# Hybrid block: RWKV recurrence, gated convolution, memory attention, output projection

A Trainium2 kernel in Tile, and a series of changes to it. Each change is traced through the code, then its result is given.

The kernel normalises 1024 tokens of width 1024, streams weight tiles from DRAM, and forms each dense product from three matmuls over high and low parts of the fp32 operands. The recurrent branch works in chunks of 64 tokens: `g_prep` builds the chunk operands, `g_sub` solves the triangular systems, and `g_pre` with `g_chain` carries the state `s0` through the chunks and fills `Y`. Python generators interleave these jobs with dense jobs in code order, and `mix` sets the pace by the step counts. PSUM is eight one-bank slots: two each for tags `d`, `g` and `ry`, one each for `tr` and `sas`. Tile derives the semaphores and the slot releases from the accesses to each tile.

## The inputs

The reference program's inputs, by name, type and shape:

~~~text
x: float32 [1, 1024, 1024]
mem: float32 [1, 256, 1024]
g_norm: float32 [1, 1024]
w_in: float32 [1, 1024, 12416]
mu_shift: float32 [1, 3200]
w0: float32 [1, 1024]
w_decay_up: float32 [1, 64, 1024]
a0: float32 [1, 1024]
w_aaa_up: float32 [1, 64, 1024]
k_k: float32 [1, 1024]
k_a: float32 [1, 1024]
r_k: float32 [1, 16, 64]
gn_g: float32 [1, 1024]
gn_b: float32 [1, 1024]
w_proj_rwkv: float32 [1, 1024, 1024]
w_vres_down: float32 [0, 1024, 32]
mu_vres: float32 [0, 32]
v0: float32 [0, 1024]
w_vres_up: float32 [0, 32, 1024]
b_glu: float32 [1, 2048]
w_dw: float32 [1, 31, 1024]
b_dw: float32 [1, 1024]
ln_g: float32 [1, 1024]
ln_b: float32 [1, 1024]
w_proj_conv: float32 [1, 1024, 1024]
b_proj_conv: float32 [1, 1024]
g_mem_norm: float32 [1, 1024]
w_mem_kv: float32 [1, 1024, 2048]
w_proj_mem: float32 [1, 1024, 1024]
w_out: float32 [1, 1024, 1024]
g_final: float32 [1024]
~~~

## The kernel

This version passes the check below. Parts that the changes do not touch are left out, as marked.

~~~python
from contextlib import ExitStack
import numpy as np
import concourse.bass as bass
import concourse.tile as tile
from concourse import mybir
from concourse.masks import make_identity
from concourse._compat import with_exitstack
F32 = mybir.dt.float32
F32R = mybir.dt.float32r
AF = mybir.ActivationFunctionType
ALU = mybir.AluOpType
AX = mybir.AxisListType
PSUM = bass.MemoryType.PSUM
DRAM = bass.MemoryType.DRAM
P = 128
D = 1024
S = 1024
M = 256
KT = D // P
HS = 512
C = 64
CPH = HS // C
NG = 4
SUBW = 3
GNW = 1
CHN = 23
NR = 32 // NG
NCH = S // C
RMS_EPS = 1e-6
LN_EPS = 1e-5
GN_EPS = 64e-5
PAIR_EVERY = 34.0
TAP = 1.4
LOS = (13, 14, 15, 16, 17)
LNS = 1.4
# ... lines 36 to 38 left out
DECAY_C = float(np.exp(-0.5))
T_R, T_K, T_V, T_LO, T_RG = 0, 8, 16, 24, 25
T_GA, T_GB, T_CG, T_Q, T_MG, T_M0 = 33, 41, 49, 57, 65, 73
T_PR, T_PC, T_PM, T_KM, T_VM, T_WO = 97, 105, 113, 121, 129, 137
N_WT = 145
VCOLS = {}
# ... lines 45 to 50 left out
N_VEC = _n
@with_exitstack
def hybrid_kernel(ctx: ExitStack, tc: tile.TileContext, x: bass.AP, mem: bass.AP, wt: bass.AP,
                  vecs: bass.AP, wup: bass.AP, gfin: bass.AP, out: bass.AP):
    nc = tc.nc
    act, dve, pool, pe = nc.scalar, nc.vector, nc.gpsimd, nc.tensor
    const = ctx.enter_context(tc.tile_pool(name="const", bufs=1))
    wp = ctx.enter_context(tc.tile_pool(name="wp", bufs=2))
    ps = ctx.enter_context(tc.tile_pool(name="ps", bufs=1, space=PSUM))
    dram = ctx.enter_context(tc.tile_pool(name="dram", bufs=1, space=DRAM))
    def bank(tag, bufs=1):
        return ps.tile([P, HS], F32, name=tag, tag=tag, bufs=bufs)
    ident = const.tile([P, P], F32, name="ident")
    make_identity(nc, ident)
    vec = const.tile([P, N_VEC], F32, name="vec")
    nc.scalar.dma_start(out=vec, in_=vecs)
    def vcol(name, j):
        o, w = VCOLS[name]
        return vec[:, o + j:o + j + 1]
    def vall(name):
        o, w = VCOLS[name]
        return vec[:, o:o + w]
    def derived(name, src, mul, add):
        w = src.shape[1]
        t = const.tile([P, w], F32, name=name)
        dve.tensor_scalar(out=t, in0=src, scalar1=mul, scalar2=add, op0=ALU.mult, op1=ALU.add)
        return t
# ... lines 78 to 89 left out
    nhalf = const.tile([P, 8], F32, name="nhalf")
    dve.memset(nhalf, -0.5)
    def rsqrt(out_ap, in_ap, mul, add):
        pool.tensor_scalar(out=out_ap, in0=in_ap, scalar1=mul, scalar2=add, op0=ALU.mult, op1=ALU.add)
        p0 = in_ap.shape[0]
        n = in_ap.shape[1]
        base = 0 if p0 == P else P - p0
        pool.tensor_tensor(out=out_ap, in0=out_ap, in1=nhalf[base:P, 0:n], op=ALU.pow)
    def split_sb(src, hi, lo, scale=None, eng=None):
        if scale is None:
            act.copy(hi, src)
            (eng or dve).tensor_tensor(out=lo, in0=src, in1=hi.bitcast(F32), op=ALU.subtract)
        else:
            act.activation(hi, src, AF.Copy, scale=scale)
            dve.scalar_tensor_tensor(out=lo, in0=src, scalar=scale, in1=hi.bitcast(F32),
                                     op0=ALU.mult, op1=ALU.subtract)
    class Stream:
        def __init__(self, order, pl, raw=1, parts=2):
            self.order, self.n_dma, self.n_split, self.n_use = order, 0, 0, 0
            self.pl, self.bufs = pl, (raw, parts)
            self.raw, self.parts, self.eng = {}, {}, dve
        def load(self, upto):
            while self.n_dma < min(upto, len(self.order)):
                wf = self.pl.tile([P, D], F32, name="wf", tag="wf", bufs=self.bufs[0])
                nc.sync.dma_start(out=wf, in_=wt[self.order[self.n_dma]])
                self.raw[self.n_dma] = wf
                self.n_dma += 1
        def split(self, upto):
            while self.n_split < min(upto, len(self.order)):
                self.load(self.n_split + 1)
                wh = self.pl.tile([P, D], F32R, name="wh", tag="wh", bufs=self.bufs[1])
                wl = self.pl.tile([P, D], F32R, name="wl", tag="wl", bufs=self.bufs[1])
                split_sb(self.raw.pop(self.n_split), wh, wl, eng=self.eng if self.n_split else dve)
                self.parts[self.n_split] = (wh, wl)
                self.n_split += 1
        def get(self, idx):
            n = self.n_use
            assert self.order[n] == idx, (n, idx, self.order[n])
            self.split(n + 1)
            self.n_use += 1
            self.load(n + 1 + self.bufs[0])
            return self.parts.pop(n)
        def ahead(self):
            self.split(self.n_use + 1)
            self.load(self.n_use + 1 + self.bufs[0])
# ... lines 135 to 151 left out
    def jb(name, *idx):
        return [(name, i) for i in idx]
# ... lines 154 to 171 left out
    def mm3(po, terms):
        n = 3 * len(terms)
        i = 0
        for (lh, ll, rh, rl) in terms:
            for l, r in ((lh, rh), (lh, rl), (ll, rh)):
                pe.matmul(po, lhsT=l, rhs=r, start=(i == 0), stop=(i == n - 1))
                i += 1
    o_mem_d = [dram.tile([P, S], F32, name=f"o_mem_d{j}") for j in range(KT)]
    o_rwkv_d = [dram.tile([P, S], F32, name=f"o_rwkv_d{j}") for j in range(KT)]
    y1_d = [dram.tile([P, S], F32, name=f"y1_d{j}") for j in range(KT)]
    y2_d = [dram.tile([P, S], F32, name=f"y2_d{j}") for j in range(KT)]
    cv_d = [dram.tile([P, S], F32, name=f"cv_d{j}") for j in range(KT)]
    g1_d = [dram.tile([P, S], F32, name=f"g1_d{j}") for j in range(KT)]
    g0_d = [dram.tile([P, S], F32, name=f"g0_d{j}") for j in range(KT)]
    g2_d = [dram.tile([P, S], F32, name=f"g2_d{j}") for j in range(KT)]
    sc_d = [dram.tile([P, S], F32, name=f"sc_d{j}") for j in range(KT)]
    h_stack = ExitStack()
    hp = h_stack.enter_context(tc.tile_pool(name="hp", bufs=1, side="right", reuse_waits="tile"))
    hH = hp.tile([P, KT, S], F32R, name="hH")
    hL = hp.tile([P, KT, S], F32R, name="hL")
    def g_norm(src, ntok, gname, pl, oH, oL):
# ... lines 193 to 195 left out
        for t in range(n_):
            xt_.append(pl.tile([P, D], F32, name="nxt", tag="nxt", bufs=n_))
# ... lines 198 to 201 left out
        for e in range(n_ // per):
            xs = xt_[e * per:(e + 1) * per]
            ss = pl.tile([P, 4], F32, name="nss", tag="nss", bufs=2)
            rs = pl.tile([P, 4], F32, name="nrs", tag="nrs", bufs=2)
            for t in range(per):
                xt = xs[t]
                sq = pl.tile([P, D], F32, name="nsq", tag="nsq", bufs=1)
# ... lines 209 to 213 left out
            for k in range(KT):
                tp = bank(("g", "ry")[k % 2], 2)
                for t in range(per):
                    pe.transpose(tp[:, t * P:(t + 1) * P], xs[t][:, k * P:(k + 1) * P], ident)
                sl = slice(e * n, (e + 1) * n)
                act.activation(oH[:, k, sl], tp[:, :n], AF.Copy, scale=vcol(gname, k))
# ... lines 220 to 222 left out
    def g_load_o(op, src, scale, oH, oL, dt):
        for k in range(KT):
            st = op.tile([P, S], F32, name="ost", tag="ost", bufs=1)
            nc.sync.dma_start(out=st, in_=src[k])
            act.activation(oH[:, k, :], st, AF.Copy, scale=scale)
            dve.scalar_tensor_tensor(out=oL[:, k, :], in0=st, scalar=scale, in1=oH[:, k, :].bitcast(F32),
                                     op0=ALU.mult, op1=ALU.subtract)
            yield dt
    def split_tiles(op):
        return op.tile([P, KT, S], F32R, name="oH"), op.tile([P, KT, S], F32R, name="oL")
    banks = {"n": 0, "tags": ("d",)}
    def dense_bank():
        banks["n"] += 1
        return bank(banks["tags"][banks["n"] % len(banks["tags"])], 2)
    def g_dense(idx, done, rh=None, rl=None, pre=None):
        wh, wl = stream.get(idx)
        rh, rl = (hH, hL) if rh is None else (rh, rl)
        for e in range(2):
            if pre is not None:
                pre(e)
            po = dense_bank()
            sl = slice(e * HS, (e + 1) * HS)
            n = 0
            for k in range(KT):
                ks_ = slice(k * P, (k + 1) * P)
                for l, r in ((wh, rh), (wh, rl), (wl, rh)):
                    pe.matmul(po, lhsT=l[:, ks_], rhs=r[:, k, sl], start=(n == 0), stop=(n == 3 * KT - 1))
                    n += 1
                    if n % 4 == 0 and n < 3 * KT:
                        yield
            if e == 0:
                stream.ahead()
            done(e, po)
            yield
    def seq(*gens):
        for g_ in gens:
            yield from g_
    def mix(gens, steps=60):
        live = [[g_, n, a_, b_, 0] for g_, n, a_, b_ in gens]
        for i in range(steps):
            t = (i + 1) / steps
            for it in live:
                want = (t - it[2]) / (it[3] - it[2]) * it[1]
                while it[0] is not None and it[4] < want:
                    it[4] += 1
                    if next(it[0], "end") == "end":
                        it[0] = None
        for it in live:
            if it[0] is not None:
                for _ in it[0]:
                    pass
    late = {}
    lo_gen = g_dense(T_LO, lambda e, po: late["lo"](e, po))
    with tc.tile_pool(name="prep", bufs=1, reuse_waits="tile") as pl:
        for i, _ in enumerate(g_norm(x, S, "g_norm", pl, hH, hL)):
            if i in LOS:
                next(lo_gen)
    with tc.tile_pool(name="rk", bufs=1, reuse_waits="tile") as rk:
        def so(par):
            return 0 if par else C
        def ko(par):
            return C if par else 0
        cmask = []
        for par in range(2):
            cm = rk.tile([P, P], F32, name=f"cmask{par}")
            dve.memset(cm, 1.0)
            for b in range(2):
                rows = slice(b * C, (b + 1) * C)
                for off, base in ((so(par), -1), (ko(par), 0)):
                    pool.affine_select(out=cm[rows, off:off + C], in_=cm[rows, off:off + C], pattern=[[1, C]],
                                       base=base, channel_multiplier=-1, compare_op=ALU.is_ge, fill=0.0)
            cmask.append(cm)
        rmask = rk.tile([P, HS], F32, name="rmask")
        dve.memset(rmask, 1.0)
        dve.memset(rmask.rearrange("p (c t) -> p c t", t=C)[:, :, 0:1], 0.0)
        bones = rk.tile([P, P], F32R, name="bones")
        tb = rk.tile([P, P], F32, name="tb", tag="t_x", bufs=2)
# ... lines 300 to 303 left out
        s0 = [rk.tile([P, P], F32, name=f"s0_{i}") for i in range(2)]
        for t in s0:
            dve.memset(t, 0.0)
        TT = rk.tile([P, 8, C], F32, name="TT")
        for r in (0, C):
            dve.memset(TT[r:r + 32, :, 32:C], 0.0)
        E1 = rk.tile([P, CPH, C + 1], F32, name="e1")
        dve.memset(E1[:, :, 0:1], 1.0)
        ud = [dram.tile([2, 2 * CPH, 32, 32], F32, name=f"ud{i}") for i in range(2)]
        wd = [dram.tile([2, 2 * CPH, 32, 32], F32, name=f"wd{i}") for i in range(2)]
        ssd = [dram.tile([2, 2, CPH, 32], F32, name=f"ssd{i}") for i in range(2)]
        def shift(po, e, ti, dst, lc):
            act.activation(dst, po, AF.Copy, scale=omm[:, ti:ti + 1])
            dve.scalar_tensor_tensor(out=dst[:, 1:HS], in0=po[:, 0:HS - 1], scalar=vcol("mu", ti),
                                     in1=dst[:, 1:HS], op0=ALU.mult, op1=ALU.add)
            if e == 0:
                act.activation(lc, po[:, HS - 1:HS], AF.Copy, scale=vcol("mu", ti))
            else:
                dve.tensor_tensor(out=dst[:, 0:1], in0=dst[:, 0:1], in1=lc, op=ALU.add)
        def ch(ap):
            return ap.rearrange("p (c t) -> p c t", t=C)
        def fl(ap):
            return ap.rearrange("p a t -> p (a t)")
        lox = rk.tile([P, 2, S], F32R, name="lox")
        KS, RS, VS, SG, LC = {}, {}, {}, {}, {}
        def done_lo(e, po):
            if e == 0:
                LC["lo"] = rk.tile([P, 1], F32, name="lc", tag="lc", bufs=4)
            lo = rk.tile([P, HS], F32, name="lo", tag="ks", bufs=2)
# ... lines 333 to 335 left out
            tmp = rk.tile([P, HS], F32, name="lot", tag="o", bufs=2).bitcast(F32R)
# ... lines 337 to 343 left out
        def done_shift(store, j, base, tag, bufs):
            def f(e, po):
                if e == 0:
                    LC[tag] = rk.tile([P, 1], F32, name="lc", tag="lc", bufs=4)
                t = rk.tile([P, HS], F32, name=tag, tag=tag, bufs=bufs)
                store[j, e] = t
                shift(po, e, base + j, t, LC[tag])
            return f
        def done_sg(j):
            def f(e, po):
                th = rk.tile([P, HS], F32, name="sg", tag="sg", bufs=2)
                SG[j, e] = th
                act.activation(th, po, AF.Tanh, scale=0.5)
                dve.scalar_tensor_tensor(out=th, in0=th, scalar=1.0, in1=po, op0=ALU.add, op1=ALU.mult)
            return f
        def done_m(j):
            dst = (g0_d + g1_d + g2_d)[j]
            def f(e, po):
                t = rk.tile([P, HS], F32, name="gt", tag="o", bufs=2)
                act.activation(t, po, AF.Tanh, scale=0.5)
                nc.sync.dma_start(out=dst[:, e * HS:(e + 1) * HS], in_=t)
            return f
# ... lines 366 to 378 left out
        AR, BK, GG, PCS, LORA, RKP = {}, {}, {}, {}, {}, {}
        def head_sums(po, t):
            hi = rk.tile([P, HS], F32R, name="hsh", tag="hsh", bufs=1)
            lo = rk.tile([P, HS], F32R, name="hsl", tag="hsl", bufs=1)
            split_sb(t, hi, lo)
            pe.matmul(po, lhsT=bones, rhs=hi, start=True, stop=False)
            pe.matmul(po, lhsT=bones, rhs=lo, start=False, stop=True)
        def g_prep(j, e):
            sl = slice(e * HS, (e + 1) * HS)
            un = (2 * j + e) % 2
            if e == 0:
                wu = rk.tile([P, 2, P], F32, name="wu", tag="t_x", bufs=2)
                wuH = rk.tile([P, 2, P], F32R, name="wuH", tag="wuH", bufs=1)
                wuL = rk.tile([P, 2, P], F32R, name="wuL", tag="wuL", bufs=1)
# ... lines 393 to 397 left out
            def lora(half):
                po = bank("g", 2)
                pe.matmul(po, lhsT=wuH[:, half, :], rhs=lox[:, half, sl], start=True, stop=False)
                pe.matmul(po, lhsT=wuL[:, half, :], rhs=lox[:, half, sl], start=False, stop=True)
                return po
            po = lora(0)
            lw = rk.tile([P, HS], F32, name="lw", tag="t_lw", bufs=1)
# ... lines 405 to 408 left out
            ta = rk.tile([P, HS], F32, name="ta2", tag="t_ta", bufs=1)
# ... lines 410 to 416 left out
            pc = rk.tile([P, CPH], F32, name="pc", tag="pc", bufs=3)
# ... lines 418 to 420 left out
            kk2 = rk.tile([P, HS], F32, name="kk2", tag="t_x", bufs=2)
# ... lines 422 to 425 left out
            sst = rk.tile([P, HS], F32, name="sst", tag="t_x", bufs=2)
# ... lines 427 to 429 left out
            ar = rk.tile([P, CPH, 2, C], F32, name="ar", tag="ar", bufs=3)
            bk = rk.tile([P, CPH, 2, C], F32, name="bk", tag="bk", bufs=3)
            AR[j, e], BK[j, e] = ar, bk
            def half(t, par, own):
                return t[:, par::2, (so(par) if own else ko(par)) // C, :]
            def chp(ap, par):
                return ap.rearrange("p (c t) -> p c t", t=C)[:, par::2, :]
# ... lines 437 to 440 left out
            u = rk.tile([P, HS], F32, name="u", tag="t_x", bufs=2)
# ... lines 442 to 459 left out
            g = rk.tile([P, 2, 2, 4, P], F32, name="g", tag="g", bufs=3)
# ... lines 461 to 477 left out
        def g_sub(j, e):
            un = (2 * j + e) % 2
            g = GG[j, e]
            U = rk.tile([NG * 32, 32, 32], F32, name="U", tag="U", bufs=1)
            W = rk.tile([NG * 32, NR, 32], F32, name="W", tag="W")
            rb = rk.tile([NG * 32, 32], F32, name="rb", tag="rb", bufs=2)
# ... lines 484 to 491 left out
            for q in range(NG):
                ps_ = slice(q * 32, (q + 1) * 32)
                pool.tensor_copy(fl(W[ps_])[:, q::32 + NG], rb[ps_, q::NG])
            pool.tensor_tensor(out=U, in0=U, in1=rb[:, None, :].broadcast_to([NG * 32, 32, 32]), op=ALU.mult)
            yield
            tm = rk.tile([NG * 32, max(-(-(i + 1) // NG) * (31 - i) for i in range(31))], F32, name="tm", tag="tm")
# ... lines 498 to 509 left out
            wb = rk.tile([P, 8, 32], F32, name="wb", tag="wb")
            zt = rk.tile([P, 8, 32], F32, name="zt", tag="zt")
            for par in range(2):
                r0 = so(par)
                for b in range(2):
                    rows = slice(r0 + b * 32, r0 + (b + 1) * 32)
                    nc.sync.dma_start(out=wb[rows], in_=wd[un][b, par::2].rearrange("i s t -> s i t"))
            for par in range(2):
                for b in range(2):
                    rows = slice(so(par) + b * 32, so(par) + (b + 1) * 32)
                    dve.transpose(out=TT[rows, :, b * 32:(b + 1) * 32], in_=wb[rows])
            for _ in range(SUBW):
                yield
            zp = bank("tr")
            for i in range(8):
                for par in range(2):
                    r0 = so(par)
                    r1 = r0 + 32
                    pe.matmul(zp[r1:r1 + 32, i * 32:(i + 1) * 32], lhsT=g[r0:r1, par, i // 4, i % 4, r1:r1 + 32],
                              rhs=TT[r0:r1, i, 0:32], start=True, stop=True)
            for par in range(2):
                r1 = so(par) + 32
                act.copy(fl(zt[r1:r1 + 32]), zp[r1:r1 + 32, 0:256])
            yield
            zp2 = bank("tr")
            for i in range(8):
                for par in range(2):
                    r1 = so(par) + 32
                    pe.matmul(zp2[r1:r1 + 32, i * 32:(i + 1) * 32], lhsT=wb[r1:r1 + 32, i, :],
                              rhs=zt[r1:r1 + 32, i, :], start=True, stop=True)
            for par in range(2):
                r1 = so(par) + 32
                act.copy(TT[r1:r1 + 32, :, 0:32], zp2[r1:r1 + 32, 0:256].rearrange("p (i t) -> p i t", t=32))
            yield
        state = [0]
        def g_pre(j, e, q, g, bk, v, Y):
            tkp = bank("tr")
            for cc in range(4):
                pe.transpose(tkp[:, cc * P:(cc + 1) * P], fl(bk[:, q * 4 + cc, :, :]), ident)
            tk = rk.tile([P, 4, P], F32, name="tk", tag="tk", bufs=2)
            act.copy(tk, tkp.rearrange("p (c t) -> p c t", t=P))
            yield
            vtp = bank("tr")
            for cc in range(2):
                c = q * 4 + cc * 2
                pe.transpose(vtp[:, cc * P:(cc + 1) * P], v[:, c * C:(c + 2) * C], ident)
            sav = rk.tile([P, 4, P], F32, name="sav", tag="sav", bufs=2)
            for par in range(2):
                rows = slice(ko(par), ko(par) + C)
                act.copy(sav[rows, par::2, :], vtp[rows, 0:2 * P].rearrange("p (c t) -> p c t", t=P))
            yield
            zv = vtp[:, 2 * P:4 * P]
            u1 = bank("g", 2)
            uv = u1.rearrange("p (k c h t) -> p k c h t", k=2, c=2, h=2)
            for n in range(4):
                cc2, hh = n // 2, n % 2
                vsl = slice(hh * C, (hh + 1) * C)
                for par in range(2):
                    own = slice(so(par), so(par) + C)
                    oth = slice(ko(par), ko(par) + C)
                    cc = cc2 * 2 + par
                    gc = g[:, par, hh, q * 2 + cc2]
                    pe.matmul(uv[own, 0, cc2, hh, :], lhsT=TT[own, hh * 4 + q * 2 + cc2, :], rhs=tk[own, cc, vsl],
                              start=True, stop=True)
                    pe.matmul(zv[own, n * C:(n + 1) * C], lhsT=gc[oth, own], rhs=sav[oth, cc, vsl],
                              start=True, stop=True)
            for n in range(4):
                cc2, hh = n // 2, n % 2
                for par in range(2):
                    own = slice(so(par), so(par) + C)
                    oth = slice(ko(par), ko(par) + C)
                    pe.matmul(uv[own, 1, cc2, hh, :], lhsT=TT[own, hh * 4 + q * 2 + cc2, :],
                              rhs=g[own, par, hh, q * 2 + cc2, oth], start=True, stop=True)
            act.copy(fl(Y[:, q * 2:q * 2 + 2, :]), zv)
            for par in range(2):
                own = slice(so(par), so(par) + C)
                oth = slice(ko(par), ko(par) + C)
                act.copy(tk[own, par::2, :], uv[own, 0].rearrange("p c h t -> p c (h t)"))
                act.copy(g[own, par, :, q * 2:q * 2 + 2, oth], uv[own, 1].rearrange("p c h t -> p h c t"))
            yield (tk, sav)
        def g_chain(j, e):
            g, ar, bk, pc = GG.pop((j, e)), AR.pop((j, e)), BK.pop((j, e)), PCS.pop((j, e))
            v = VS.pop((j, e))
            if e == 0:
                dve.memset(s0[state[0]], 0.0)
            Y = rk.tile([P, 4, P], F32, name="Y", tag="Y", bufs=1)
            st = rk.tile([P, 4, 2, 6], F32, name="st", tag="st", bufs=1)
            pre = [g_pre(j, e, q, g, bk, v, Y) for q in range(2)]
            got = None
            for got in pre[0]:
                yield
            bp = bank("g", 2)
            head_sums(bp, RKP.pop((j, e)))
            bv = rk.tile([P, HS], F32, name="bv", tag="bv", bufs=1)
            dve.tensor_tensor(out=bv, in0=bp, in1=v, op=ALU.mult)
            for q in range(2):
                tk, sav = got
                ry = bank("ry", 2)
                for cc in range(4):
                    c = q * 4 + cc
                    par = c % 2
                    cg = e * CPH + c
                    own = slice(so(par), so(par) + C)
                    cs = slice(cc * P, (cc + 1) * P)
                    S0, S1 = s0[state[0]], s0[1 - state[0]]
                    pe.matmul(ry[:, cs], lhsT=fl(ar[:, c, :, :]), rhs=S0, start=True, stop=True)
                    dve.tensor_tensor(out=sav[own, cc, :], in0=ry[own, cs], in1=Y[own, c // 2, :], op=ALU.add)
                    if cg < NCH - 1:
                        sp = rk.tile([P, P], F32, name="sp", tag="sp", bufs=1)
                        act.activation(sp, S0, AF.Copy, scale=pc[:, c:c + 1])
                    yield
                    if cg < NCH - 1:
                        sn = bank("sas")
                        pe.matmul(sn[:, 0:P], lhsT=tk[:, cc, :], rhs=sav[:, cc, :], start=True, stop=True)
                        for hh in range(2):
                            vsl = slice(hh * C, (hh + 1) * C)
                            dve.scalar_tensor_tensor(out=S1[vsl, vsl], in0=sn[vsl, vsl], scalar=pc[vsl, c:c + 1],
                                                     in1=sp[vsl, vsl], op0=ALU.mult, op1=ALU.add)
                        state[0] = 1 - state[0]
                    if q == 0 and cc < 3:
                        got = next(pre[1])
                    yield
                yp = bank("tr")
                for n in range(4):
                    cc2, hh = n // 2, n % 2
                    for par in range(2):
                        oth = slice(ko(par), ko(par) + C)
                        pe.matmul(yp[oth, n * C:(n + 1) * C], lhsT=g[:, par, hh, q * 2 + cc2, oth],
                                  rhs=sav[:, cc2 * 2 + par, hh * C:(hh + 1) * C], start=True, stop=True)
                act.copy(fl(Y[:, q * 2:q * 2 + 2, :]), yp[:, 0:2 * P])
                yield
                ryv = ry.rearrange("p (c t) -> p c t", t=P)
                for par in range(2):
                    oth = slice(ko(par), ko(par) + C)
                    dve.tensor_tensor(out=Y[oth, q * 2:q * 2 + 2, :], in0=Y[oth, q * 2:q * 2 + 2, :],
                                      in1=ryv[oth, par::2, :], op=ALU.add)
                for c2 in range(q * 2, q * 2 + 2):
                    for hh in range(2):
                        dve.bn_stats(out=st[:, c2, hh, :], in_=Y[:, c2, hh * C:(hh + 1) * C])
                yield
            n2 = CPH
            stv = st.rearrange("p c h s -> p (c h) s")
            mn = rk.tile([P, n2], F32, name="mn", tag="mn", bufs=1)
            vr = rk.tile([P, n2], F32, name="vr", tag="vr", bufs=1)
            df = rk.tile([P, n2], F32, name="df", tag="df", bufs=1)
# ... lines 655 to 666 left out
            for _ in range(GNW):
                yield
            ytp = bank("tr")
            for c in range(4):
                pe.transpose(ytp[:, c * P:(c + 1) * P], Y[:, c, :], ident)
            o = rk.tile([P, HS], F32, name="o", tag="o", bufs=2)
            dve.scalar_tensor_tensor(out=o, in0=ytp, scalar=vcol("gn_g", j), in1=bv, op0=ALU.mult, op1=ALU.add)
# ... lines 674 to 677 left out
        def jobs(lst):
            return seq(*[tile_job(*a_) for a_ in lst])
        n_steps = {"dense": 12, "prep": 13, "sub": 20 + SUBW, "chain": CHN + 2 * GNW}
        make = {"prep": g_prep, "sub": g_sub, "chain": g_chain}
        for lst, work in schedule:
            gens = [(jobs(lst), n_steps["dense"] * len(lst), 0.0, 1.0)] if lst else []
            for w_, a_, b_ in work:
                gens.append((seq(*[make[n_](j_, e_) for n_, j_, e_ in w_]),
# ... lines 686 to 688 left out
    def background(dt):
        for lane in lanes.values():
            lane[0] = min(lane[0] + dt, 3.0) if not lane[1] else lane[0] + dt
            while lane[0] > 0 and lane[1]:
                t = next(lane[1][0], "end")
                if t == "end":
                    lane[1].pop(0)
                else:
                    lane[0] -= t
    def later(name, gen):
        lanes.setdefault(name, [0.0, []])[1].append(gen)
    def run(gen):
        for dt in gen:
            background(dt or 0.85)
    def drain(*names):
        for n_ in names or list(lanes):
            while lanes.get(n_) and lanes[n_][1]:
                for _ in lanes[n_][1].pop(0):
                    pass
    cs_stack, kv_stack, at_stack, pm_stack = ExitStack(), ExitStack(), ExitStack(), ExitStack()
    def opened(stack, name, **kw):
        return stack.enter_context(tc.tile_pool(name=name, bufs=1, reuse_waits="tile", **kw))
    cv = opened(cs_stack, "cv")
    csum = cv.tile([P, S], F32, name="csum")
    wdw = cv.tile([P, 31 * 8], F32, name="wdw")
    dve.tensor_scalar(out=wdw, in0=vall("w_dw"), scalar1=0.5, scalar2=None, op0=ALU.mult)
    UP = {}
    def done_gb(j):
        def f(e, po):
            if e == 0:
                UP[j] = cv.tile([P, 30 + S], F32, name="up", tag="up", bufs=2)
                pool.memset(UP[j][:, 0:30], 0.0)
            act.activation(UP[j][:, 30 + e * HS:30 + (e + 1) * HS], po, AF.Tanh, scale=0.5, bias=bgh[:, 8 + j:9 + j])
        return f
    def done_ga(j):
        def f(e, po):
            ta = cv.tile([P, HS], F32, name="ta", tag="ta", bufs=2)
            act.activation(ta, po, AF.Identity, bias=vcol("b_glu", j))
            u = UP[j][:, 30 + e * HS:30 + (e + 1) * HS]
            dve.scalar_tensor_tensor(out=u, in0=u, scalar=1.0, in1=ta, op0=ALU.add, op1=ALU.mult)
            if e == 1:
                later("conv", g_taps(j))
        return f
    def g_taps(j):
        up = UP.pop(j)
        ac = cv.tile([P, S], F32, name="ac", tag="ac", bufs=2)
# ... lines 735 to 747 left out
    kmH = kv.tile([P, KT, M], F32R, name="kmH")
    kmL = kv.tile([P, KT, M], F32R, name="kmL")
    vmH = kv.tile([P, 2, D], F32R, name="vmH")
    vmL = kv.tile([P, 2, D], F32R, name="vmL")
    mem_stack = ExitStack()
    mp = opened(mem_stack, "memT")
    mH = mp.tile([P, KT, M], F32R, name="mH")
    mL = mp.tile([P, KT, M], F32R, name="mL")
# ... lines 756 to 760 left out
    VP = []
# ... lines 762 to 796 left out
    AT = {}
    def done_q(i):
        def f(e, po):
            if i % 2 == 0 and e == 0:
                AT["q"] = tuple(AT["a"].tile([P, 2, S], F32R, name=n_, tag=n_) for n_ in ("qH", "qL"))
            qH, qL = AT["q"]
            sl = slice(e * HS, (e + 1) * HS)
            act.copy(qH[:, i % 2, sl], po)
            dve.tensor_tensor(out=qL[:, i % 2, sl], in0=po, in1=qH[:, i % 2, sl].bitcast(F32), op=ALU.subtract)
        return f
    def done_mg(i):
        def f(e, po):
            if i % 2 == 0 and e == 0:
                AT["sg"] = AT["a"].tile([P, 2, S], F32, name="sg", tag="sg")
            sg = AT["sg"][:, i % 2, e * HS:(e + 1) * HS]
            act.activation(sg, po, AF.Tanh, scale=0.5)
            dve.scalar_tensor_tensor(out=sg, in0=sg, scalar=1.0, in1=po, op0=ALU.add, op1=ALU.mult)
        return f
    def done_cg(j):
        def f(e, po):
            t = cv.tile([P, HS], F32, name="cg", tag="ta", bufs=2)
            act.activation(t, po, AF.Tanh, scale=0.5)
            dve.scalar_tensor_tensor(out=t, in0=t, scalar=1.0, in1=po, op0=ALU.add, op1=ALU.mult)
            nc.sync.dma_start(out=sc_d[j][:, e * HS:(e + 1) * HS], in_=t)
        return f
    def g_scores(hd):
        at = AT["p"]
        qH, qL = AT["q"]
        pr = at.tile([P, KT, M], F32, name="pr", tag="pr")
        AT["pr"] = pr
        for t2 in range(4):
# ... lines 828 to 833 left out
            mx = at.tile([P, 2], F32, name="mx", tag="mx", bufs=2)
            sm = at.tile([P, 2], F32, name="sm", tag="sm", bufs=2)
# ... lines 836 to 844 left out
    def g_probs(hd):
        at, pr = AT["p"], AT["pr"]
        pH = at.tile([P, 2, S], F32R, name="pH", tag="pH")
        pL = at.tile([P, 2, S], F32R, name="pL", tag="pL")
# ... lines 849 to 858 left out
    def g_att(hd):
        at, (pH, pL) = AT["p"], AT["ph"]
        for i in range(2):
            f0 = (2 * hd + i) * P
            for e in range(2):
                om = at.tile([P, HS], F32, name="om", tag="om", bufs=2)
# ... lines 865 to 871 left out
    def g_mem(i):
        for _ in mnorm:
            yield 0.2
    def g_stats(mean, rstd):
# ... lines 876 to 884 left out
        for j in range(KT + 1):
            if j < KT:
                xc[j] = cv.tile([P, S], F32, name="xs", tag="ac", bufs=2)
                nc.sync.dma_start(out=xc[j], in_=cv_d[j])
            if j > 0:
# ... lines 890 to 894 left out
                if j == 1:
                    dve.tensor_copy(vs, x_)
                else:
                    pool.tensor_tensor(out=vs, in0=vs, in1=x_, op=ALU.add)
            yield 1.0
        yield SD2
        vp = bank("sas")
        for t in range(KT):
            pe.matmul(vp[:, t:t + 1], lhsT=vs[:, t * P:(t + 1) * P], rhs=ones[:, 0:1], start=True, stop=True)
        vt = pm.tile([P, KT], F32, name="vt")
        vr = pm.tile([P, KT], F32, name="vr")
# ... lines 906 to 908 left out
        for e in range(2):
            po = bank("ry", 2)
            for u in range(4):
                t = e * 4 + u
                dg = pm.tile([P, P], F32, name="dg", tag="dg", bufs=2)
                dve.tensor_scalar(out=dg, in0=ident, scalar1=vr[:, t:t + 1], scalar2=None, op0=ALU.mult)
                pe.matmul(po[:, u * P:(u + 1) * P], lhsT=ones, rhs=dg, start=True, stop=True)
            act.copy(rstd[:, e * HS:(e + 1) * HS], po)
            yield 1.0
    def g_ln(ln, mean, rstd, cH, cL):
        n = 2 * KT
        xs, sg = {}, {}
        for i in range(-2, n + 1):
            if 0 <= i + 2 < n:
                j, sl = (i + 2) // 2, slice((i + 2) % 2 * HS, ((i + 2) % 2 + 1) * HS)
                xs[i + 2] = ln.tile([P, HS], F32, name="xv", tag="xv", bufs=3)
                nc.sync.dma_start(out=xs[i + 2], in_=cv_d[j][:, sl])
            if 0 <= i + 1 < n:
                j, sl = (i + 1) // 2, slice((i + 1) % 2 * HS, ((i + 1) % 2 + 1) * HS)
                sg[i + 1] = ln.tile([P, HS], F32, name="lsg", tag="lsg", bufs=2)
                nc.sync.dma_start(out=sg[i + 1], in_=sc_d[j][:, sl])
                dve.tensor_tensor(out=xs[i + 1], in0=xs[i + 1], in1=mean[:, sl], op=ALU.subtract)
            if 0 <= i < n:
# ... lines 932 to 935 left out
                th = ln.tile([P, HS], F32, name="lth", tag="lth", bufs=2)
# ... lines 937 to 946 left out
    for n_, i_ in att_jobs:
        run(g_dense(kinds[n_] + i_, done[n_](i_)) if n_ in done else other[n_](i_))
        if (n_, i_) == ("att", 3):
            at_stack.close()
            kv_stack.close()
            banks["tags"] = ("d", "g")
            pm = AT["pm"] = opened(pm_stack, "pm")
            mean = pm.tile([P, S], F32, name="mean")
            rstd = pm.tile([P, S], F32, name="rstd")
            AT["ones"] = pm.tile([P, P], F32, name="ones")
# ... lines 957 to 966 left out
    GY = {}
    def pre_load(pl, j, *srcs):
        def f(e):
            for n_, src in srcs:
                GY[n_, e] = pl.tile([P, HS], F32, name=n_, tag=n_, bufs=2)
                nc.sync.dma_start(out=GY[n_, e], in_=src[j][:, e * HS:(e + 1) * HS])
        return f
    def done_pm(j):
        def f(e, po):
            sl = slice(e * HS, (e + 1) * HS)
            g = GY["mg2", e]
            dve.scalar_tensor_tensor(out=g, in0=g, scalar=1.0, in1=po, op0=ALU.add, op1=ALU.mult)
            nc.sync.dma_start(out=y1_d[j][:, sl], in_=g)
        return f
# ... lines 981 to 987 left out
    def g_wo(pl, fh, hi, lo, dt):
        fs = slice(fh * HS, (fh + 1) * HS)
        for k in range(KT):
            st = w0.tile([P, HS], F32, name="wst", tag="wst", bufs=2)
            nc.sync.dma_start(out=st, in_=wt[T_WO + k][:, fs])
            split_sb(st, hi[:, k, :], lo[:, k, :])
            yield dt
    def wo_tiles(pl):
        return pl.tile([P, KT, HS], F32R, name="woH"), pl.tile([P, KT, HS], F32R, name="woL")
# ... lines 997 to 1001 left out
    def done_pc(j):
        def f(e, po):
            sl = slice(e * HS, (e + 1) * HS)
            g, yp = GY["lth", e], GY["lsg", e]
            y = ln.tile([P, HS], F32, name="y", tag="xv", bufs=3)
            act.activation(y, po, AF.Identity, bias=vcol("b_pc", j))
            dve.scalar_tensor_tensor(out=y, in0=g, scalar=1.0, in1=y, op0=ALU.add, op1=ALU.mult)
            dve.tensor_tensor(out=y, in0=y, in1=yp, op=ALU.add)
            nc.sync.dma_start(out=y2_d[j][:, sl], in_=y)
        return f
# ... lines 1012 to 1017 left out
    def done_pr(j):
        def f(e, po):
            sl = slice(e * HS, (e + 1) * HS)
            g, yp = GY["g0", e], GY["yp", e]
            dve.scalar_tensor_tensor(out=g, in0=g, scalar=1.0, in1=po, op0=ALU.add, op1=ALU.mult)
            dve.tensor_tensor(out=g, in0=g, in1=yp, op=ALU.add)
            split_sb(g, yH[:, j, sl], yL[:, j, sl], 0.5)
        return f
    for j in range(KT):
        run(g_dense(T_PR + j, done_pr(j), orH, orL, pre_load(yo, j, ("g0", g0_d), ("yp", y2_d))))
    drain()
    ro_stack.close()
    with tc.tile_pool(name="wo1", bufs=1, reuse_waits="tile") as w1:
        wo.append(wo_tiles(w1))
        gf = w1.tile([P, D], F32, name="gf")
        nc.scalar.dma_start(out=gf, in_=gfin.broadcast_to([P, D]))
        xr = []
        for t in range(KT):
            xt = w1.tile([P, D], F32, name=f"xr{t}")
            nc.scalar.dma_start(out=xt, in_=x[t * P:(t + 1) * P, :])
            xr.append(xt)
        ss = w1.tile([P, KT, 2], F32, name="fss")
        e0 = w1.tile([P, KT], F32, name="fe")
        rs = w1.tile([P, KT], F32, name="frs")
        g1 = g_wo(w1, 1, *wo[1], 0.0)
        for fh in range(2):
            fs = slice(fh * HS, (fh + 1) * HS)
            oh, ol = wo[fh]
            for t in range(KT):
                tl = slice(t * P, (t + 1) * P)
                po = dense_bank()
                mm3(po, [(yH[:, k, tl], yL[:, k, tl], oh[:, k, :], ol[:, k, :]) for k in range(KT)])
                next(g1, None)
                dve.tensor_tensor(out=xr[t][:, fs], in0=xr[t][:, fs], in1=po, op=ALU.add)
                sq = w1.tile([P, HS], F32, name="sq", tag="sq", bufs=2)
# ... lines 1053 to 1065 left out
def _layout(inputs):
    def a(n):
        return np.ascontiguousarray(np.asarray(inputs[n]))
    def ftiles(w):
        n = w.shape[1] // P
        return w.reshape(KT, P, n, P).transpose(2, 1, 0, 3).reshape(n, P, D)
    wkv = a("w_mem_kv")[0]
    vm = wkv[:, D:].reshape(4, 2, P, 2, HS).transpose(3, 0, 2, 1, 4).reshape(8, P, D)
    wt = np.concatenate([ftiles(a("w_in")[0]), ftiles(a("w_proj_rwkv")[0]), ftiles(a("w_proj_conv")[0]),
                         ftiles(a("w_proj_mem")[0]), ftiles(wkv[:, :D]), vm, a("w_out")[0].reshape(KT, P, D)])
    rows = [a("g_norm")[0], a("g_mem_norm")[0], a("mu_shift")[0], a("w0")[0], a("a0")[0], a("k_k")[0],
            a("k_a")[0], a("r_k")[0].reshape(-1), a("gn_g")[0], a("gn_b")[0], a("b_glu")[0], a("b_dw")[0],
            a("ln_g")[0], a("ln_b")[0], a("b_proj_conv")[0], a("w_dw")[0].reshape(-1)]
    vecs = np.concatenate(rows).reshape(-1, P).T
    wup = np.stack([np.concatenate([a(n)[0], a(n)[0]]) for n in ("w_decay_up", "w_aaa_up")], axis=1)
    return [a("x")[0], a("mem")[0], wt, vecs, wup, a("g_final").reshape(1, D)]
_NAMES = ["x", "mem", "wt", "vecs", "wup", "gfin"]
def kernel(**inputs):
    import concourse.bacc as _bacc
    import concourse.tile as _tile
    from concourse import mybir as _mybir
    from concourse.bass_utils import run_bass_kernel_spmd as _run
    nc = _bacc.Bacc("TRN2", target_bir_lowering=False, num_devices=1)
    arrays, args = {}, []
    for name, a in zip(_NAMES, _layout(inputs)):
        a = np.ascontiguousarray(a)
        arrays[f"in_{name}_dram"] = a
        args.append(nc.dram_tensor(f"in_{name}_dram", a.shape, _mybir.dt.from_np(a.dtype), kind="ExternalInput").ap())
    args.append(nc.dram_tensor("out_0_dram", (S, D), _mybir.dt.from_np(np.dtype("float32")), kind="ExternalOutput").ap())
# ... lines 1095 to 1099 left out
~~~

## The check

Each version is built for the chip and then run in the instruction-level simulator with its race detector on. The run must end, and the outputs must be finite and agree with the reference within bounds. A version can fail by a data race (a PSUM bank conflict among them), a semaphore race, a deadlock, NaN or inf, wrong values, a read of memory that it has not written, or a refusal by the build. The simulator fills memory that was never written with NaN and refuses most reads of bytes that still belong to an earlier tile. Tile gives a tile its slot at its first write; tiles of one tag take their slots in the order in which the code first writes them, while other ready work may be reordered; a deadlock over slots is found when the kernel is built.

## Change 1, to the kernel above

~~~diff
--- before.py
+++ after.py
@@ -29,6 +29,7 @@
 RMS_EPS = 1e-6
 LN_EPS = 1e-5
 GN_EPS = 64e-5
+NOSYNC = mybir.DependencyInfo(mybir.DependencyClass.NoSync, mybir.DependencyReason.DATA)
 PAIR_EVERY = 34.0
 TAP = 1.4
 LOS = (13, 14, 15, 16, 17)
@@ -542,7 +543,7 @@
                 act.copy(TT[r1:r1 + 32, :, 0:32], zp2[r1:r1 + 32, 0:256].rearrange("p (i t) -> p i t", t=32))
             yield
         state = [0]
-        def g_pre(j, e, q, g, bk, v, Y):
+        def g_pre(j, e, q, g, bk, v):
             tkp = bank("tr")
             for cc in range(4):
                 pe.transpose(tkp[:, cc * P:(cc + 1) * P], fl(bk[:, q * 4 + cc, :, :]), ident)
@@ -558,7 +559,16 @@
                 rows = slice(ko(par), ko(par) + C)
                 act.copy(sav[rows, par::2, :], vtp[rows, 0:2 * P].rearrange("p (c t) -> p c t", t=P))
             yield
-            zv = vtp[:, 2 * P:4 * P]
+            ry = bank("ry", 2)
+            first = {}
+            def begin(own, oth, cols, **kw):
+                for rows in (own, oth):
+                    mm = pe.matmul(ry[rows, cols], lhsT=kw["lhsT"][oth, rows], rhs=kw["rhs"],
+                                   start=rows.start not in first, stop=False, skip_group_check=True)
+                    if rows.start in first:
+                        tc.add_manual_dep(mm.ins, first[rows.start].name, NOSYNC, reason="sums begun in order")
+                    else:
+                        first[rows.start] = mm.ins
             u1 = bank("g", 2)
             uv = u1.rearrange("p (k c h t) -> p k c h t", k=2, c=2, h=2)
             for n in range(4):
@@ -571,8 +581,8 @@
                     gc = g[:, par, hh, q * 2 + cc2]
                     pe.matmul(uv[own, 0, cc2, hh, :], lhsT=TT[own, hh * 4 + q * 2 + cc2, :], rhs=tk[own, cc, vsl],
                               start=True, stop=True)
-                    pe.matmul(zv[own, n * C:(n + 1) * C], lhsT=gc[oth, own], rhs=sav[oth, cc, vsl],
-                              start=True, stop=True)
+                    begin(own, oth, slice(cc * P + hh * C, cc * P + (hh + 1) * C), lhsT=gc,
+                          rhs=sav[oth, cc, vsl])
             for n in range(4):
                 cc2, hh = n // 2, n % 2
                 for par in range(2):
@@ -580,13 +590,12 @@
                     oth = slice(ko(par), ko(par) + C)
                     pe.matmul(uv[own, 1, cc2, hh, :], lhsT=TT[own, hh * 4 + q * 2 + cc2, :],
                               rhs=g[own, par, hh, q * 2 + cc2, oth], start=True, stop=True)
-            act.copy(fl(Y[:, q * 2:q * 2 + 2, :]), zv)
             for par in range(2):
                 own = slice(so(par), so(par) + C)
                 oth = slice(ko(par), ko(par) + C)
                 act.copy(tk[own, par::2, :], uv[own, 0].rearrange("p c h t -> p c (h t)"))
                 act.copy(g[own, par, :, q * 2:q * 2 + 2, oth], uv[own, 1].rearrange("p c h t -> p h c t"))
-            yield (tk, sav)
+            yield (tk, sav, ry)
         def g_chain(j, e):
             g, ar, bk, pc = GG.pop((j, e)), AR.pop((j, e)), BK.pop((j, e)), PCS.pop((j, e))
             v = VS.pop((j, e))
@@ -594,7 +603,7 @@
                 dve.memset(s0[state[0]], 0.0)
             Y = rk.tile([P, 4, P], F32, name="Y", tag="Y", bufs=1)
             st = rk.tile([P, 4, 2, 6], F32, name="st", tag="st", bufs=1)
-            pre = [g_pre(j, e, q, g, bk, v, Y) for q in range(2)]
+            pre = [g_pre(j, e, q, g, bk, v) for q in range(2)]
             got = None
             for got in pre[0]:
                 yield
@@ -603,8 +612,7 @@
             bv = rk.tile([P, HS], F32, name="bv", tag="bv", bufs=1)
             dve.tensor_tensor(out=bv, in0=bp, in1=v, op=ALU.mult)
             for q in range(2):
-                tk, sav = got
-                ry = bank("ry", 2)
+                tk, sav, ry = got
                 for cc in range(4):
                     c = q * 4 + cc
                     par = c % 2
@@ -612,8 +620,9 @@
                     own = slice(so(par), so(par) + C)
                     cs = slice(cc * P, (cc + 1) * P)
                     S0, S1 = s0[state[0]], s0[1 - state[0]]
-                    pe.matmul(ry[:, cs], lhsT=fl(ar[:, c, :, :]), rhs=S0, start=True, stop=True)
-                    dve.tensor_tensor(out=sav[own, cc, :], in0=ry[own, cs], in1=Y[own, c // 2, :], op=ALU.add)
+                    pe.matmul(ry[:, cs], lhsT=fl(ar[:, c, :, :]), rhs=S0, start=False, stop=False,
+                              skip_group_check=True)
+                    dve.tensor_copy(sav[own, cc, :], ry[own, cs])
                     if cg < NCH - 1:
                         sp = rk.tile([P, P], F32, name="sp", tag="sp", bufs=1)
                         act.activation(sp, S0, AF.Copy, scale=pc[:, c:c + 1])
@@ -629,20 +638,20 @@
                     if q == 0 and cc < 3:
                         got = next(pre[1])
                     yield
-                yp = bank("tr")
                 for n in range(4):
                     cc2, hh = n // 2, n % 2
                     for par in range(2):
+                        own = slice(so(par), so(par) + C)
                         oth = slice(ko(par), ko(par) + C)
-                        pe.matmul(yp[oth, n * C:(n + 1) * C], lhsT=g[:, par, hh, q * 2 + cc2, oth],
-                                  rhs=sav[:, cc2 * 2 + par, hh * C:(hh + 1) * C], start=True, stop=True)
-                act.copy(fl(Y[:, q * 2:q * 2 + 2, :]), yp[:, 0:2 * P])
+                        cc = cc2 * 2 + par
+                        pe.matmul(ry[oth, cc * P + hh * C:cc * P + (hh + 1) * C],
+                                  lhsT=g[own, par, hh, q * 2 + cc2, oth], rhs=sav[own, cc, hh * C:(hh + 1) * C],
+                                  start=False, stop=True, skip_group_check=True)
                 yield
                 ryv = ry.rearrange("p (c t) -> p c t", t=P)
                 for par in range(2):
                     oth = slice(ko(par), ko(par) + C)
-                    dve.tensor_tensor(out=Y[oth, q * 2:q * 2 + 2, :], in0=Y[oth, q * 2:q * 2 + 2, :],
-                                      in1=ryv[oth, par::2, :], op=ALU.add)
+                    act.copy(Y[oth, q * 2:q * 2 + 2, :], ryv[oth, par::2, :])
                 for c2 in range(q * 2, q * 2 + 2):
                     for hh in range(2):
                         dve.bn_stats(out=st[:, c2, hh, :], in_=Y[:, c2, hh * C:(hh + 1) * C])
~~~

The change sums the terms of `Y` in the PSUM bank `ry`: `begin` opens both row halves in `g_pre`, and the `S0` product and the final product over `own` rows add to them. Two things are to be checked: whether every `start=False` matmul into `ry` runs after the matmul that clears its rows, and whether each `Y` block receives both row halves of `sav` exactly once.

`so(0)` is 64 and `ko(0)` is 0, so at `n` = 0, `par` = 0 `begin` issues two `start=True` matmuls, into `ry[64:128, 0:64]` and `ry[0:64, 0:64]`. Each clears its two quadrants over the whole bank. Every later `begin` matmul has an edge to `first[rows.start]`, and the `S0` product rewrites begun columns, so the clears come first. Each `oth` block gets `sav[oth]` in `begin` and `sav[own]` in the last loop, 64 rows each, once. Both places hold.

What decides is the row tile. The matmul into `ry[0:64, 0:64]` contracts over partitions 0-63. At `par` = 1, `own` is 0-63 and `oth` is 64-127, so `begin` writes `ry[0:64, 128:192]` from partitions 64-127. The edge between these two is `NOSYNC`: it fixes issue order and carries no wait for completion. Row tiles run concurrently in the array. The Trainium skill, "PSUM — Partial Sum Buffer", has writes from different row tiles of one tiling mode into one bank and quadrant collide when nothing synchronises them. These two, 64 columns each, race on partitions 0-63.

Verdict: it fails with a data race.

Result: the version failed with a data race.

~~~text
PsumBankConflict: PSUM bank conflict (core 0): PE WRITE(ry_1256) and the earlier PE WRITE(ry_1256) both use PSUM bank 2, partitions 0-31, and nothing orders them: the earlier instruction is PE instruction #545 and engine PE is only synchronized with PE instructions through #538. PSUM collision: two Tensor Engine matmuls from different row tiles (stationary operands at SBUF partitions 0 and 64, tiling mode 64x64) write the same PSUM bank quadrant (partitions 0-63 and 0-63) without ordering. The PE array runs different row tiles of one tiling mode concurrently; on trn2 this is NRT error 1004 (PSUM_COLLISION) at 4 or more fp32 columns per matmul and silently wrong sums at 1-2 columns. Order the two with a semaphore wait, or put them on different banks. (neuron-cc's scheduler fences such pairs, in a pass concourse does not run; Tile serializes the accesses to each PSUM bank.)
[cut]
~~~

## Change 2, to the kernel above

~~~diff
--- before.py
+++ after.py
@@ -23,12 +23,13 @@
 NG = 4
 SUBW = 3
 GNW = 1
-CHN = 23
+CHN = 28
 NR = 32 // NG
 NCH = S // C
 RMS_EPS = 1e-6
 LN_EPS = 1e-5
 GN_EPS = 64e-5
+NOSYNC = mybir.DependencyInfo(mybir.DependencyClass.NoSync, mybir.DependencyReason.DATA)
 PAIR_EVERY = 34.0
 TAP = 1.4
 LOS = (13, 14, 15, 16, 17)
@@ -542,7 +543,7 @@
                 act.copy(TT[r1:r1 + 32, :, 0:32], zp2[r1:r1 + 32, 0:256].rearrange("p (i t) -> p i t", t=32))
             yield
         state = [0]
-        def g_pre(j, e, q, g, bk, v, Y):
+        def g_pre(j, e, q, g, bk, v):
             tkp = bank("tr")
             for cc in range(4):
                 pe.transpose(tkp[:, cc * P:(cc + 1) * P], fl(bk[:, q * 4 + cc, :, :]), ident)
@@ -558,7 +559,8 @@
                 rows = slice(ko(par), ko(par) + C)
                 act.copy(sav[rows, par::2, :], vtp[rows, 0:2 * P].rearrange("p (c t) -> p c t", t=P))
             yield
-            zv = vtp[:, 2 * P:4 * P]
+            ry = bank("ry", 2)
+            first = {}
             u1 = bank("g", 2)
             uv = u1.rearrange("p (k c h t) -> p k c h t", k=2, c=2, h=2)
             for n in range(4):
@@ -571,8 +573,13 @@
                     gc = g[:, par, hh, q * 2 + cc2]
                     pe.matmul(uv[own, 0, cc2, hh, :], lhsT=TT[own, hh * 4 + q * 2 + cc2, :], rhs=tk[own, cc, vsl],
                               start=True, stop=True)
-                    pe.matmul(zv[own, n * C:(n + 1) * C], lhsT=gc[oth, own], rhs=sav[oth, cc, vsl],
-                              start=True, stop=True)
+                    mm = pe.matmul(ry[own, cc * P + hh * C:cc * P + (hh + 1) * C], lhsT=gc[oth, own],
+                                   rhs=sav[oth, cc, vsl], start=par not in first, stop=False,
+                                   skip_group_check=True)
+                    if par in first:
+                        tc.add_manual_dep(mm.ins, first[par].name, NOSYNC, reason="sums begun in order")
+                    else:
+                        first[par] = mm.ins
             for n in range(4):
                 cc2, hh = n // 2, n % 2
                 for par in range(2):
@@ -580,13 +587,12 @@
                     oth = slice(ko(par), ko(par) + C)
                     pe.matmul(uv[own, 1, cc2, hh, :], lhsT=TT[own, hh * 4 + q * 2 + cc2, :],
                               rhs=g[own, par, hh, q * 2 + cc2, oth], start=True, stop=True)
-            act.copy(fl(Y[:, q * 2:q * 2 + 2, :]), zv)
             for par in range(2):
                 own = slice(so(par), so(par) + C)
                 oth = slice(ko(par), ko(par) + C)
                 act.copy(tk[own, par::2, :], uv[own, 0].rearrange("p c h t -> p c (h t)"))
                 act.copy(g[own, par, :, q * 2:q * 2 + 2, oth], uv[own, 1].rearrange("p c h t -> p h c t"))
-            yield (tk, sav)
+            yield (tk, sav, ry, first)
         def g_chain(j, e):
             g, ar, bk, pc = GG.pop((j, e)), AR.pop((j, e)), BK.pop((j, e)), PCS.pop((j, e))
             v = VS.pop((j, e))
@@ -594,7 +600,7 @@
                 dve.memset(s0[state[0]], 0.0)
             Y = rk.tile([P, 4, P], F32, name="Y", tag="Y", bufs=1)
             st = rk.tile([P, 4, 2, 6], F32, name="st", tag="st", bufs=1)
-            pre = [g_pre(j, e, q, g, bk, v, Y) for q in range(2)]
+            pre = [g_pre(j, e, q, g, bk, v) for q in range(2)]
             got = None
             for got in pre[0]:
                 yield
@@ -603,8 +609,7 @@
             bv = rk.tile([P, HS], F32, name="bv", tag="bv", bufs=1)
             dve.tensor_tensor(out=bv, in0=bp, in1=v, op=ALU.mult)
             for q in range(2):
-                tk, sav = got
-                ry = bank("ry", 2)
+                tk, sav, ry, first = got
                 for cc in range(4):
                     c = q * 4 + cc
                     par = c % 2
@@ -612,8 +617,11 @@
                     own = slice(so(par), so(par) + C)
                     cs = slice(cc * P, (cc + 1) * P)
                     S0, S1 = s0[state[0]], s0[1 - state[0]]
-                    pe.matmul(ry[:, cs], lhsT=fl(ar[:, c, :, :]), rhs=S0, start=True, stop=True)
-                    dve.tensor_tensor(out=sav[own, cc, :], in0=ry[own, cs], in1=Y[own, c // 2, :], op=ALU.add)
+                    mm = pe.matmul(ry[:, cs], lhsT=fl(ar[:, c, :, :]), rhs=S0, start=False, stop=False,
+                                   skip_group_check=True)
+                    for begun in first.values():
+                        tc.add_manual_dep(mm.ins, begun.name, NOSYNC, reason="sums begun in order")
+                    dve.tensor_copy(sav[own, cc, :], ry[own, cs])
                     if cg < NCH - 1:
                         sp = rk.tile([P, P], F32, name="sp", tag="sp", bufs=1)
                         act.activation(sp, S0, AF.Copy, scale=pc[:, c:c + 1])
@@ -629,20 +637,19 @@
                     if q == 0 and cc < 3:
                         got = next(pre[1])
                     yield
-                yp = bank("tr")
                 for n in range(4):
                     cc2, hh = n // 2, n % 2
                     for par in range(2):
                         oth = slice(ko(par), ko(par) + C)
-                        pe.matmul(yp[oth, n * C:(n + 1) * C], lhsT=g[:, par, hh, q * 2 + cc2, oth],
-                                  rhs=sav[:, cc2 * 2 + par, hh * C:(hh + 1) * C], start=True, stop=True)
-                act.copy(fl(Y[:, q * 2:q * 2 + 2, :]), yp[:, 0:2 * P])
+                        cc = cc2 * 2 + par
+                        pe.matmul(ry[oth, cc * P + hh * C:cc * P + (hh + 1) * C],
+                                  lhsT=g[:, par, hh, q * 2 + cc2, oth], rhs=sav[:, cc, hh * C:(hh + 1) * C],
+                                  start=False, stop=True, skip_group_check=True)
                 yield
                 ryv = ry.rearrange("p (c t) -> p c t", t=P)
                 for par in range(2):
                     oth = slice(ko(par), ko(par) + C)
-                    dve.tensor_tensor(out=Y[oth, q * 2:q * 2 + 2, :], in0=Y[oth, q * 2:q * 2 + 2, :],
-                                      in1=ryv[oth, par::2, :], op=ALU.add)
+                    act.copy(Y[oth, q * 2:q * 2 + 2, :], ryv[oth, par::2, :])
                 for c2 in range(q * 2, q * 2 + 2):
                     for hh in range(2):
                         dve.bn_stats(out=st[:, c2, hh, :], in_=Y[:, c2, hh * C:(hh + 1) * C])
~~~

The change sums the terms of `Y` in `ry`, begins only the `own` blocks in `g_pre`, and adds NoSync edges from the `S0` products to the matmuls in `first`. Two things are to be checked: whether the `oth` blocks have clear written-bits when the `S0` product first reaches them, and whether neither `start=True` matmul clears the bits of a block already begun.

`first[0]` writes `ry[64:128, 0:64]` and `first[1]` writes `ry[0:64, 128:192]`, both with `start=True`. By the Trainium skill, "PSUM — Partial Sum Buffer", such a matmul clears all 512 columns of the bank on the quadrants it writes: partitions 64-127 and 0-63 here. The other six opening matmuls set bits only in `own` blocks. Each `S0` product has an edge to both entries of `first.values()`, and MATMULs start and complete in PE's program order. It therefore finds the `oth` bits clear and overwrites there, while it adds to the `own` rows whose columns it shares. The last matmul then adds over all 128 rows of `sav`.

`par` = 0 writes only rows 64-127 and `par` = 1 only rows 0-63, so neither clear can reach the other's blocks in either order. Within one `par`, each later matmul has a `NOSYNC` edge to `first[par]` and follows its clear. Among the opening matmuls each half is also fed by one row tile alone, partitions 0-63 for `par` = 0 and 64-127 for `par` = 1; the later products contract all 128 partitions and so have no second row tile. No wait between tiles is needed.

Verdict: it passes the check.

Result: the version passed the check.

## Change 3, on top of change 2

~~~diff
--- before.py
+++ after.py
@@ -23,7 +23,7 @@
 NG = 4
 SUBW = 3
 GNW = 1
-CHN = 28
+CHN = 23
 NR = 32 // NG
 NCH = S // C
 RMS_EPS = 1e-6
@@ -592,7 +592,7 @@
                 oth = slice(ko(par), ko(par) + C)
                 act.copy(tk[own, par::2, :], uv[own, 0].rearrange("p c h t -> p c (h t)"))
                 act.copy(g[own, par, :, q * 2:q * 2 + 2, oth], uv[own, 1].rearrange("p c h t -> p h c t"))
-            yield (tk, sav, ry, first)
+            yield (tk, sav, ry)
         def g_chain(j, e):
             g, ar, bk, pc = GG.pop((j, e)), AR.pop((j, e)), BK.pop((j, e)), PCS.pop((j, e))
             v = VS.pop((j, e))
@@ -609,7 +609,7 @@
             bv = rk.tile([P, HS], F32, name="bv", tag="bv", bufs=1)
             dve.tensor_tensor(out=bv, in0=bp, in1=v, op=ALU.mult)
             for q in range(2):
-                tk, sav, ry, first = got
+                tk, sav, ry = got
                 for cc in range(4):
                     c = q * 4 + cc
                     par = c % 2
@@ -617,10 +617,8 @@
                     own = slice(so(par), so(par) + C)
                     cs = slice(cc * P, (cc + 1) * P)
                     S0, S1 = s0[state[0]], s0[1 - state[0]]
-                    mm = pe.matmul(ry[:, cs], lhsT=fl(ar[:, c, :, :]), rhs=S0, start=False, stop=False,
-                                   skip_group_check=True)
-                    for begun in first.values():
-                        tc.add_manual_dep(mm.ins, begun.name, NOSYNC, reason="sums begun in order")
+                    pe.matmul(ry[:, cs], lhsT=fl(ar[:, c, :, :]), rhs=S0, start=False, stop=False,
+                              skip_group_check=True)
                     dve.tensor_copy(sav[own, cc, :], ry[own, cs])
                     if cg < NCH - 1:
                         sp = rk.tile([P, P], F32, name="sp", tag="sp", bufs=1)
@@ -956,7 +954,6 @@
         if (n_, i_) == ("att", 3):
             at_stack.close()
             kv_stack.close()
-            banks["tags"] = ("d", "g")
             pm = AT["pm"] = opened(pm_stack, "pm")
             mean = pm.tile([P, S], F32, name="mean")
             rstd = pm.tile([P, S], F32, name="rstd")
@@ -1052,7 +1049,7 @@
             oh, ol = wo[fh]
             for t in range(KT):
                 tl = slice(t * P, (t + 1) * P)
-                po = dense_bank()
+                po = bank("d", 2)
                 mm3(po, [(yH[:, k, tl], yL[:, k, tl], oh[:, k, :], ol[:, k, :]) for k in range(KT)])
                 next(g1, None)
                 dve.tensor_tensor(out=xr[t][:, fs], in0=xr[t][:, fs], in1=po, op=ALU.add)
~~~

The change drops the manual edges from the `S0` products to the matmuls in `first`, lowers `CHN`, and keeps dense outputs in tag `d`. Two things are to be checked: whether each `S0` product still runs after both `start=True` matmuls whose clears cover its rows of `ry`, and whether every dense `po` in tag `d` gets a slot without a circular wait.

The `S0` product for `cc` = 0 writes `ry[:, 0:128]`. It shares bytes with `first[0]` at `ry[64:128, 0:64]` and none with `first[1]` at `ry[0:64, 128:192]`. Dependencies on a PSUM tile are kept per bank, however, and `ry`, 512 fp32 columns, is exactly one bank. `tk, sav, ry = got` is reached only after `g_pre` has written all eight opening matmuls; for `q` = 1 the third `next(pre[1])` comes at `cc` = 2. Each product therefore follows both clears in PE's queue, where MATMULs start and complete in order. `CHN` only paces `mix`; it leaves the order inside one chain alone.

Tag `d` has two slots. In the last loop each of sixteen `po` tiles takes 24 matmuls and then one reader, the `dve.tensor_tensor` into `xr[t][:, fs]`. A third `po` waits for the first's reader, which needs only its own matmuls and the load of `xr[t]`. The `fh` = 1 weights are filled by eight `next(g1, None)` calls during `fh` = 0. In `g_dense`, `pre(e)` precedes `po` and `done(e, po)` follows its matmuls. No reader waits for a later `po`, so no circle closes.

Verdict: it passes the check.

Result: the version passed the check.

## Change 4, on top of change 3

~~~diff
--- before.py
+++ after.py
@@ -23,13 +23,12 @@
 NG = 4
 SUBW = 3
 GNW = 1
-CHN = 23
+CHN = 21
 NR = 32 // NG
 NCH = S // C
 RMS_EPS = 1e-6
 LN_EPS = 1e-5
 GN_EPS = 64e-5
-NOSYNC = mybir.DependencyInfo(mybir.DependencyClass.NoSync, mybir.DependencyReason.DATA)
 PAIR_EVERY = 34.0
 TAP = 1.4
 LOS = (13, 14, 15, 16, 17)
@@ -231,17 +230,13 @@
             yield dt
     def split_tiles(op):
         return op.tile([P, KT, S], F32R, name="oH"), op.tile([P, KT, S], F32R, name="oL")
-    banks = {"n": 0, "tags": ("d",)}
-    def dense_bank():
-        banks["n"] += 1
-        return bank(banks["tags"][banks["n"] % len(banks["tags"])], 2)
     def g_dense(idx, done, rh=None, rl=None, pre=None):
         wh, wl = stream.get(idx)
         rh, rl = (hH, hL) if rh is None else (rh, rl)
         for e in range(2):
             if pre is not None:
                 pre(e)
-            po = dense_bank()
+            po = bank("d", 2)
             sl = slice(e * HS, (e + 1) * HS)
             n = 0
             for k in range(KT):
@@ -559,34 +554,23 @@
                 rows = slice(ko(par), ko(par) + C)
                 act.copy(sav[rows, par::2, :], vtp[rows, 0:2 * P].rearrange("p (c t) -> p c t", t=P))
             yield
+            u1 = bank("tr")
+            uv = u1.rearrange("p (k c h t) -> p k c h t", k=2, c=2, h=2)
             ry = bank("ry", 2)
-            first = {}
-            u1 = bank("g", 2)
-            uv = u1.rearrange("p (k c h t) -> p k c h t", k=2, c=2, h=2)
-            for n in range(4):
-                cc2, hh = n // 2, n % 2
+            for n, (cc2, hh) in enumerate(((0, 0), (0, 1), (1, 0), (1, 1))):
                 vsl = slice(hh * C, (hh + 1) * C)
                 for par in range(2):
                     own = slice(so(par), so(par) + C)
                     oth = slice(ko(par), ko(par) + C)
                     cc = cc2 * 2 + par
                     gc = g[:, par, hh, q * 2 + cc2]
-                    pe.matmul(uv[own, 0, cc2, hh, :], lhsT=TT[own, hh * 4 + q * 2 + cc2, :], rhs=tk[own, cc, vsl],
-                              start=True, stop=True)
-                    mm = pe.matmul(ry[own, cc * P + hh * C:cc * P + (hh + 1) * C], lhsT=gc[oth, own],
-                                   rhs=sav[oth, cc, vsl], start=par not in first, stop=False,
-                                   skip_group_check=True)
-                    if par in first:
-                        tc.add_manual_dep(mm.ins, first[par].name, NOSYNC, reason="sums begun in order")
-                    else:
-                        first[par] = mm.ins
-            for n in range(4):
-                cc2, hh = n // 2, n % 2
-                for par in range(2):
-                    own = slice(so(par), so(par) + C)
-                    oth = slice(ko(par), ko(par) + C)
-                    pe.matmul(uv[own, 1, cc2, hh, :], lhsT=TT[own, hh * 4 + q * 2 + cc2, :],
-                              rhs=g[own, par, hh, q * 2 + cc2, oth], start=True, stop=True)
+                    tt = TT[own, hh * 4 + q * 2 + cc2, :]
+                    cols = slice(cc * P + hh * C, cc * P + (hh + 1) * C)
+                    first = n == 0 and par == 0
+                    pe.matmul(ry[own, cols], lhsT=gc[oth, own], rhs=sav[oth, cc, vsl], start=first, stop=False)
+                    pe.matmul(uv[own, 0, cc2, hh, :], lhsT=tt, rhs=tk[own, cc, vsl], start=True, stop=True)
+                    pe.matmul(ry[oth, cols], lhsT=gc[oth, oth], rhs=sav[oth, cc, vsl], start=first, stop=False)
+                    pe.matmul(uv[own, 1, cc2, hh, :], lhsT=tt, rhs=gc[own, oth], start=True, stop=True)
             for par in range(2):
                 own = slice(so(par), so(par) + C)
                 oth = slice(ko(par), ko(par) + C)
@@ -615,11 +599,9 @@
                     par = c % 2
                     cg = e * CPH + c
                     own = slice(so(par), so(par) + C)
-                    cs = slice(cc * P, (cc + 1) * P)
                     S0, S1 = s0[state[0]], s0[1 - state[0]]
-                    pe.matmul(ry[:, cs], lhsT=fl(ar[:, c, :, :]), rhs=S0, start=False, stop=False,
-                              skip_group_check=True)
-                    dve.tensor_copy(sav[own, cc, :], ry[own, cs])
+                    pe.matmul(ry[:, cc * P:(cc + 1) * P], lhsT=fl(ar[:, c, :, :]), rhs=S0, start=False, stop=False)
+                    act.copy(sav[own, cc, :], ry[own, cc * P:(cc + 1) * P])
                     if cg < NCH - 1:
                         sp = rk.tile([P, P], F32, name="sp", tag="sp", bufs=1)
                         act.activation(sp, S0, AF.Copy, scale=pc[:, c:c + 1])
@@ -635,19 +617,17 @@
                     if q == 0 and cc < 3:
                         got = next(pre[1])
                     yield
-                for n in range(4):
-                    cc2, hh = n // 2, n % 2
+                for cc2, hh in ((0, 0), (0, 1), (1, 0), (1, 1)):
+                    vsl = slice(hh * C, (hh + 1) * C)
                     for par in range(2):
+                        own = slice(so(par), so(par) + C)
                         oth = slice(ko(par), ko(par) + C)
                         cc = cc2 * 2 + par
-                        pe.matmul(ry[oth, cc * P + hh * C:cc * P + (hh + 1) * C],
-                                  lhsT=g[:, par, hh, q * 2 + cc2, oth], rhs=sav[:, cc, hh * C:(hh + 1) * C],
-                                  start=False, stop=True, skip_group_check=True)
-                yield
-                ryv = ry.rearrange("p (c t) -> p c t", t=P)
+                        pe.matmul(ry[oth, cc * P + hh * C:cc * P + (hh + 1) * C], lhsT=g[own, par, hh, q * 2 + cc2, oth],
+                                  rhs=sav[own, cc, vsl], start=False, stop=True)
                 for par in range(2):
                     oth = slice(ko(par), ko(par) + C)
-                    act.copy(Y[oth, q * 2:q * 2 + 2, :], ryv[oth, par::2, :])
+                    act.copy(Y[oth, q * 2:q * 2 + 2, :], ry.rearrange("p (c t) -> p c t", t=P)[oth, par::2, :])
                 for c2 in range(q * 2, q * 2 + 2):
                     for hh in range(2):
                         dve.bn_stats(out=st[:, c2, hh, :], in_=Y[:, c2, hh * C:(hh + 1) * C])
~~~

The change begins both row halves of `ry` in `g_pre`, drops the manual edges and `skip_group_check`, moves `u1` to tag `tr`, and contracts the last matmuls over `own`. Two things are to be checked: whether each `start=False` matmul into `ry` runs after the matmul that clears its rows, and whether the group check accepts the sums in `ry` and their reads while open.

`first` is true only at `n` = 0, `par` = 0, where `start=True` goes to `ry[64:128, 0:64]` and `ry[0:64, 0:64]`. The two clears cover all four quadrants, and the remaining opening matmuls on this bank stand behind them in PE's order. The first read of an open sum is `act.copy(sav[own, cc, :], ...)` in `g_chain`, and this one comes only after the opening matmuls.

The failure lies among those matmuls. At `par` = 0 the write to `ry[0:64, 0:64]` uses `gc[oth, oth]`, stationary partitions 0-63. At `par` = 1, `own` is 0-63 and `oth` is 64-127, so `ry[own, cols]` is `ry[0:64, 128:192]` fed from partitions 64-127. These are two row tiles of 64x64 writing quadrants 0 and 1 of one bank. Both sit on PE's queue, whose order does not keep them apart: tiles of the array overlap in time. The Trainium skill, "PSUM — Partial Sum Buffer", leaves that synchronisation to software. At 64 columns a chip would raise a collision too, so this is a data race.

Verdict: it fails with a data race.

Result: the version failed with a data race.

~~~text
PsumBankConflict: PSUM bank conflict (core 0): PE WRITE(ry_1266) and the earlier PE WRITE(ry_1266) both use PSUM bank 2, partitions 0-31, and nothing orders them: the earlier instruction is PE instruction #549 and engine PE is only synchronized with PE instructions through #538. PSUM collision: two Tensor Engine matmuls from different row tiles (stationary operands at SBUF partitions 0 and 64, tiling mode 64x64) write the same PSUM bank quadrant (partitions 0-63 and 0-63) without ordering. The PE array runs different row tiles of one tiling mode concurrently; on trn2 this is NRT error 1004 (PSUM_COLLISION) at 4 or more fp32 columns per matmul and silently wrong sums at 1-2 columns. Order the two with a semaphore wait, or put them on different banks. (neuron-cc's scheduler fences such pairs, in a pass concourse does not run; Tile serializes the accesses to each PSUM bank.)
[cut]
~~~
